# A change to a kernel

A Trainium2 kernel in Tile. Each change is traced through the code before it is run; then its result is given, and at the end why.

## The reference

~~~python
import math
import jax, jax.numpy as jnp
from jax import lax
import numpy as np
D_MODEL = 2048
BATCH = 1
SEQ = 1024
DEPTH = 1
PLE_DIM = 256
ATTN_WIDTH = D_MODEL // 2
POOL_WIDTH = D_MODEL - ATTN_WIDTH
HEAD_DIM = 64
N_HEADS = ATTN_WIDTH // HEAD_DIM
N_KV_HEADS = max(1, N_HEADS // 8)
KV_GROUP = N_HEADS // N_KV_HEADS
WINDOW = 128
BLOCK = WINDOW
POOL_WINDOWS = (2, 4, 8, 16)
N_POOL_GROUPS = len(POOL_WINDOWS)
POOL_GROUP_DIM = POOL_WIDTH // N_POOL_GROUPS
REL_BUCKETS = 32
REL_MAX_DIST = 128
LN_EPS = 1e-5
DEEPNORM_ALPHA = (2.0 * DEPTH) ** 0.25
DEEPNORM_BETA = (8.0 * DEPTH) ** -0.25
Q_COLS = N_HEADS * HEAD_DIM
KV_COLS = N_KV_HEADS * HEAD_DIM
SPLIT_SIZES = (Q_COLS, KV_COLS, KV_COLS, ATTN_WIDTH, POOL_WIDTH, POOL_WIDTH)
SPLIT_POINTS = tuple(int(c) for c in np.cumsum(SPLIT_SIZES)[:-1])
IN_COLS = int(sum(SPLIT_SIZES))
kernel_name = "hymba_swa_sink_pool_deepnorm"
def t5_causal_bucket(dist):
    max_exact = REL_BUCKETS // 2
    d = jnp.maximum(dist, 0)
    d_f = jnp.maximum(d, 1).astype(jnp.float32)
    large = max_exact + (jnp.log(d_f / max_exact) / math.log(REL_MAX_DIST / max_exact)
                         * (REL_BUCKETS - max_exact)).astype(jnp.int32)
    large = jnp.minimum(large, REL_BUCKETS - 1)
    return jnp.where(d < max_exact, d, large)
def band_geometry():
    qq = jnp.arange(BLOCK)[:, None]
    kk = jnp.arange(2 * BLOCK)[None, :]
    dist = qq + BLOCK - kk
    in_window = (dist >= 0) & (dist < WINDOW)
    return dist, in_window
def layer_norm(x, gain, bias):
    xf = x.astype(jnp.float32)
    mu = jnp.mean(xf, axis=-1, keepdims=True)
    var = jnp.mean(jnp.square(xf - mu), axis=-1, keepdims=True)
    y = (xf - mu) * lax.rsqrt(var + LN_EPS)
    return (y * gain.astype(jnp.float32) + bias.astype(jnp.float32)).astype(x.dtype)
def banded_sink_attention(q, k, v, sinks, bias_hqk, valid):
    B, S, _ = q.shape
    nblk = S // BLOCK
    qb = q.reshape(B, nblk, BLOCK, N_KV_HEADS, KV_GROUP, HEAD_DIM)
    pad = ((0, 0), (BLOCK, 0), (0, 0))
    kp = jnp.pad(k, pad).reshape(B, nblk + 1, BLOCK, N_KV_HEADS, HEAD_DIM)
    vp = jnp.pad(v, pad).reshape(B, nblk + 1, BLOCK, N_KV_HEADS, HEAD_DIM)
    kb = jnp.concatenate([kp[:, :-1], kp[:, 1:]], axis=2)
    vb = jnp.concatenate([vp[:, :-1], vp[:, 1:]], axis=2)
    scale = 1.0 / math.sqrt(HEAD_DIM)
    scores = jnp.einsum('bnqhgd,bnkhd->bnhgqk', qb, kb).astype(jnp.float32) * scale
    scores = scores + bias_hqk[None, None]
    scores = jnp.where(valid[None, :, None, None], scores, -1e30)
    s_sink = sinks.astype(jnp.float32).reshape(N_KV_HEADS, KV_GROUP)[None, None, :, :, None, None]
    m = jnp.maximum(jnp.max(scores, axis=-1, keepdims=True), s_sink)
    e = jnp.exp(scores - m)
    denom = jnp.sum(e, axis=-1, keepdims=True) + jnp.exp(s_sink - m)
    probs = (e / denom).astype(v.dtype)
    out = jnp.einsum('bnhgqk,bnkhd->bnqhgd', probs, vb)
    return out.reshape(B, S, N_HEADS * HEAD_DIM)
def multiscale_pool(u, w_pool, pool_scale):
    B, S, _ = u.shape
    ug = u.reshape(B, S, N_POOL_GROUPS, POOL_GROUP_DIM).astype(jnp.float32)
    cs = jnp.cumsum(ug, axis=1)
    t = jnp.arange(S)
    means = []
    for g, w in enumerate(POOL_WINDOWS):
        c = cs[:, :, g]
        lagged = jnp.pad(c[:, :S - w], ((0, 0), (w, 0), (0, 0)))
        count = jnp.minimum(t + 1, w).astype(jnp.float32)[None, :, None]
        means.append((c - lagged) / count)
    pooled = jnp.stack(means, axis=2)
    diff = (pooled - ug).astype(u.dtype)
    mixed = jnp.einsum('bsgc,gcd->bsgd', diff, w_pool)
    return mixed.reshape(B, S, POOL_WIDTH) * pool_scale
def hybrid_layer(x, p_i, w_in, b_in, w_out, sinks, w_pool, pool_scale, w_ple, w_gate_ple,
                 ln_gain, ln_bias, bias_hqk, valid):
    h = jnp.einsum('bsd,dc->bsc', x, w_in) + b_in
    q, k, v, g_attn, u_pool, g_pool = jnp.split(h, SPLIT_POINTS, axis=-1)
    a = banded_sink_attention(q, k, v, sinks, bias_hqk, valid) * jax.nn.silu(g_attn)
    b = multiscale_pool(u_pool, w_pool, pool_scale) * jax.nn.silu(g_pool)
    mix = jnp.einsum('bsc,cd->bsd', jnp.concatenate([a, b], axis=-1), w_out)
    ple = jax.nn.sigmoid(jnp.einsum('bsd,de->bse', x, w_gate_ple)) * jnp.einsum('bsp,pd->bsd', p_i, w_ple)
    return layer_norm(DEEPNORM_ALPHA * x + mix + ple, ln_gain, ln_bias)
def setup_inputs(seed: int = 0) -> dict:
    key = jax.random.key(seed)
    ks = jax.random.split(key, 14)
    f32 = jnp.float32
    x = jax.random.normal(ks[0], (BATCH, SEQ, D_MODEL), f32)
    p = jax.random.normal(ks[1], (DEPTH, BATCH, SEQ, PLE_DIM), f32)
    w_in = jax.random.normal(ks[2], (DEPTH, D_MODEL, IN_COLS), f32) * D_MODEL ** -0.5
    b_in = jax.random.normal(ks[3], (DEPTH, IN_COLS), f32) * 0.02
    w_out = jax.random.normal(ks[4], (DEPTH, D_MODEL, D_MODEL), f32) * (D_MODEL ** -0.5 * DEEPNORM_BETA)
    attn_sinks = jax.random.normal(ks[5], (DEPTH, N_HEADS), f32) * 0.5
    rel_bias = jax.random.normal(ks[6], (REL_BUCKETS, N_HEADS), f32) * 0.1
    w_pool = jax.random.normal(ks[7], (DEPTH, N_POOL_GROUPS, POOL_GROUP_DIM, POOL_GROUP_DIM), f32) * POOL_GROUP_DIM ** -0.5
    pool_scale = 1.0 + 0.1 * jax.random.normal(ks[8], (DEPTH, POOL_WIDTH), f32)
    w_ple = jax.random.normal(ks[9], (DEPTH, PLE_DIM, D_MODEL), f32) * PLE_DIM ** -0.5
    w_gate_ple = jax.random.normal(ks[10], (DEPTH, D_MODEL, D_MODEL), f32) * D_MODEL ** -0.5
    ln_gain = 1.0 + 0.02 * jax.random.normal(ks[11], (DEPTH, D_MODEL), f32)
    ln_bias = 0.02 * jax.random.normal(ks[12], (DEPTH, D_MODEL), f32)
    return {"x": x, "p": p, "w_in": w_in, "b_in": b_in, "w_out": w_out,
            "attn_sinks": attn_sinks, "rel_bias": rel_bias, "w_pool": w_pool,
            "pool_scale": pool_scale, "w_ple": w_ple, "w_gate_ple": w_gate_ple,
            "ln_gain": ln_gain, "ln_bias": ln_bias}
def reference(x, p, w_in, b_in, w_out, attn_sinks, rel_bias, w_pool, pool_scale, w_ple,
              w_gate_ple, ln_gain, ln_bias):
    S = x.shape[1]
    nblk = S // BLOCK
    dist, in_window = band_geometry()
    bias_hqk = jnp.transpose(rel_bias[t5_causal_bucket(dist)], (2, 0, 1)).astype(jnp.float32)
    bias_hqk = bias_hqk.reshape(N_KV_HEADS, KV_GROUP, BLOCK, 2 * BLOCK)
    k_pos = (jnp.arange(nblk) * BLOCK - BLOCK)[:, None, None] + jnp.arange(2 * BLOCK)[None, None, :]
    valid = in_window[None] & (k_pos >= 0)
    for i in range(DEPTH):
        x = hybrid_layer(x, p[i], w_in[i], b_in[i], w_out[i], attn_sinks[i], w_pool[i],
                         pool_scale[i], w_ple[i], w_gate_ple[i], ln_gain[i], ln_bias[i],
                         bias_hqk, valid)
    return x
_drawn_inputs = setup_inputs
def setup_inputs(seed=0):
    import zlib
    import numpy as np
    out = dict(_drawn_inputs(seed))
    spreads = {}
    factors = {'b_in': 8.0,
     'attn_sinks': 61.315,
     'rel_bias': 26.333,
     'pool_scale': 3.58,
     'ln_gain': 8.44,
     'ln_bias': 8.442}
    for name, (base, spread) in spreads.items():
        noise = np.random.default_rng([zlib.crc32(name.encode()), seed]).standard_normal(out[name].shape)
        drawn = base * np.exp(spread * noise) if base else spread * noise
        out[name] = __import__('jax').numpy.asarray(drawn.astype(out[name].dtype))
    for name, factor in factors.items():
        out[name] = (out[name] * factor).astype(out[name].dtype)
    return out
~~~

## The kernel

This version passes the check below. Parts that the changes do not touch are left out, as marked.

~~~python
from contextlib import ExitStack
import numpy as np
import concourse.bass as bass
import concourse.tile as tile
from concourse import mybir
from concourse.masks import make_identity
F32 = mybir.dt.float32
F32R = mybir.dt.float32r
AF = mybir.ActivationFunctionType
ALU = mybir.AluOpType
PSUM = bass.MemoryType.PSUM
DRAM = bass.MemoryType.DRAM
P = 128
T = 512
H = 4 * P
D = 2048
NB = 16
ALPHA = 2.0 ** 0.25
EPS = 1e-5
NEG = -1e30
Q0, KB, VB, GA0, U0, GP0 = 0, 8, 9, 10, 18, 26
C_BIN, C_PS, C_G, C_B, C_SINK, C_HEAD, C_N = 0, 34, 42, 58, 74, 138, 202
UNITS = {"p1": "b11", "p2": "b21", "p6": "t2", "p5": "t1", "p7": "t3", "p3": "b22", "p4": "t4"}
ALONE = ("p1", "p2", "p6", "p5", "p7", "p3", "p4")
BESIDE = ("p1", "p2", "p5", "p6", "p7", "p3", "p4")
PLAIN = ("a11", "a12", "a21", "a22")
BANKS = ("qa", "qb"), ("qa", "qb"), ("sc", "sc")
F1, F2 = 768, 256
RAWS = 5
EARLY = (0, 1, 6, 7)
POOL_MIX = {3: 13, 2: 14, 1: 13}
class Job:
    def __init__(self, w, b0, b1, half, first, done, tokens=2 * T, plain=False, ahead=None):
        self.ahead, self.filled, self.mean, self.apart, self.wait = ahead, False, False, False, 4
        self.w, self.b, self.half, self.first, self.done = w, (b0, b1), half, first, done
        self.tokens, self.plain = tokens, plain
class Layer:
    def __init__(self, ctx, tc, x, p, win, wgate, wout, wple, wpool, cst, rel, out):
# ... lines 39 to 43 left out
        self.ps = self.pool("ps", 1, space=PSUM)
# ... lines 45 to 55 left out
        self.cst = self.fix.tile([P, C_N], F32, name="cst")
# ... lines 57 to 63 left out
    def pool(self, n, b, ctx=None, **k):
        return (ctx or self.ctx).enter_context(self.tc.tile_pool(name=n, bufs=b, **k))
    def work_pool(self, n, b, ctx):
        return self.pool(n, b, ctx, side="right", reuse_waits="tile")
    def name(self, s):
        self.n += 1
        return f"{s}_{self.n}"
    def tile(self, pool, shape, tag, dt=F32, **k):
        return pool.tile(list(shape), dt, name=self.name(tag), tag=tag, **k)
    def slot(self, dt=F32):
        return self.tile(self.slots, [P, self.slot_n], "s", dt)
    def extra(self, dt=F32):
        return self.tile(self.extras, [P, T], "e", dt)
    def bank(self, tag, bufs, shape=(P, T)):
        return self.tile(self.ps, shape, tag, bufs=bufs)
    def scratch(self, s):
        n = self.name(s)
        return self.dram.tile([P, 2 * T], F32, name=n, tag=n)
    def c(self, i, n=1):
        return self.cst[:, i : i + n]
    def tt(self, out, a, b, op, eng=None):
        return (eng or self.nc.vector).tensor_tensor(out=out, in0=a, in1=b, op=op)
    def ident_act(self, out, a, bias=0.0, scale=1.0):
        self.nc.scalar.activation(out, a, AF.Identity, bias=bias, scale=scale)
    def lo(self, out, a, hi):
        return self.tt(out, a, hi.bitcast(F32), ALU.subtract)
    def mark(self, engine, ins):
        self.latest[engine] = ins.ins
        return ins
    def load(self, out, src):
        self.nc.sync.dma_start(out=out, in_=src)
        return out
    def aside(self, out, src):
        self.nc.gpsimd.dma_start(out=out, in_=src)
    def fetch(self, src, extra=False):
        s = self.extra() if extra else self.slot()
        return self.load(s[:, : src.shape[-1]], src)
    def split(self, src, extra=False):
        n = src.shape[-1]
        hi, lo = ((self.extra if extra else self.slot)(F32R)[:, :n] for _ in range(2))
        self.nc.scalar.copy(out=hi, in_=src)
        self.lo(lo, src, hi)
        return hi, lo
    def after(self, n, fn):
        self.todo.setdefault(self.clock + n, []).append(fn)
    def tick(self):
        self.clock += 1
        for fn in self.todo.pop(self.clock, []):
            fn()
    def later(self, n, fn):
        def run():
            with ExitStack() as ctx:
                for ins in self.latest.values():
                    ctx.enter_context(self.tc.issue_after(ins))
                fn()
        self.after(n, run)
    def drain(self):
        while self.todo:
            self.tick()
    def mm3(self, ps, w, x, start, stop):
        (wh, wl), (xh, xl) = w, x
        mm = self.nc.tensor.matmul
        mm(ps, wh, xh, start=start, stop=False, skip_group_check=True)
        mm(ps, wh, xl, start=False, stop=False, skip_group_check=True)
        return mm(ps, wl, xh, start=False, stop=stop, skip_group_check=True)
    def add(self, *jobs):
        order = PLAIN if jobs[0].plain else ALONE if len(jobs) == 1 else BESIDE
        self.groups.append((jobs, order))
        self.seq += [(j, o) for o in order for j in jobs]
    def feed_raw(self, until=None):
        while self.to_feed:
            job, i = self.to_feed[0]
            if self.ring[-RAWS] not in self.freed and (until is None or (until, 1) in self.ring):
                return
            self.to_feed.pop(0)
            t = self.tile(self.rp, [P, 2 * H], "raw")
            self.raw.setdefault(job, []).append(t)
            self.load(t, job.w[job.b[i], job.half])
            self.ring.append((job, i))
    def three_sums(self, job):
        r0, r1 = self.raw[job]
        a11, a21, a22 = r0[:, :H], r1[:, :H], r1[:, H:]
        s1 = self.s1[job] = self.tile(self.sp, [P, H], "s1")
        self.tt(s1, a21, a22, ALU.add)
        self.tt(a21, a11, a21, ALU.subtract)
        self.tt(a11, s1, a11, ALU.subtract)
    def make_unit(self, i):
# ... lines 151 to 167 left out
        hi, lo = self.tile(self.wp, [P, H], "wh", F32R), self.tile(self.wp, [P, H], "wl", F32R)
# ... lines 169 to 176 left out
    def units_to(self, n):
        while self.n_split < min(n, len(self.seq)):
            self.make_unit(self.n_split)
            self.n_split += 1
    def take(self):
        i = self.n_used
        self.n_used += 1
        self.units_to(i + 4)
        return self.unit.pop(i)
    def split_unit(self, u, src):
        hi, lo = self.x_set[u] = tuple(self.tile(self.xp[u], [P, 4, self.F], f"{u}{s}", F32R) for s in "hl")
        i = 0
        for r in src:
            cast = self.split_part(u, i, r)
            i += r.shape[1] if len(r.shape) == 3 else 1
        return cast if src else None
    def split_part(self, u, i, r):
        h, l = (t[:, i : i + r.shape[1]] if len(r.shape) == 3 else t[:, i] for t in self.x_set[u])
        cast = self.copy(h, r)
        self.lo(l, r, h)
        return cast
    def two(self):
        return self.tile(self.twos, [P, 2, self.F], "two")
# ... lines 200 to 202 left out
        def fetch(u, part=None):
            h, k = int(u[2]) - 1, 2 * (int(u[1]) - 1)
            if not part:
                r[u] = [self.two() for _ in range(2)]
            for i, t in enumerate(r[u]):
                src = get(h, k + i)
                if part is None:
                    (by or (nc.sync if first else nc.scalar)).dma_start(out=t, in_=src)
                elif i == 0 and part < 2:
                    self.load(t[:, part], src[:, part])
                elif i == 1 and part == 2:
                    self.load(t, src)
        def sub(u, a, b, place):
            out = []
            for k in range(2):
                o = r[place][k] if place else self.two()
                self.tt(o, r[a][k], r[b][k], ALU.subtract)
                if keep:
                    self.load(keep[u][k], o)
                out.append(o)
            r[u] = out
        split = lambda u: self.split_unit(u, r[u])
        def begin():
            self.F = F
            if first:
                first(fetch, r)
                return
            for i, u in enumerate(("b11", "b21", "b12", "b22")):
                self.later(1 + 2 * i, lambda u=u: fetch(u))
        def s0():
            if not first:
                split("b11")
        def s1():
            cast = split("b21")
            if first:
                self.gather_behind.append(cast.ins)
            sub("t1", "b12", "b11", "b11")
        def s2():
            split("t1")
            if first:
                self.later(2, lambda: sub("t2", "b22", "t1", None))
            else:
                sub("t2", "b22", "t1", None if keep else "t1")
        def s3():
            split("t2")
            sub("t3", "b22", "b12", "b12")
        def s4():
            split("t3")
            sub("t4", "b21", "t2", "b21")
# ... lines 252 to 254 left out
        def fetch(i):
            if i < 7:
                u = UNITS[BESIDE[i]]
                h, k = int(u[2:] or 1) - 1, 2 * (int(u[1]) - 1)
                r[u] = []
                for n in range(2):
                    src = keep[u][n] if u in keep else get(h, k + n)
                    r[u] += [self.fetch(src[:, m]) for m in range(2)]
# ... lines 263 to 268 left out
            def rest():
                for n in range(2, 4):
                    self.split_part(u, n, pieces[n])
                fetch(i + 3)
# ... lines 273 to 276 left out
        def begin():
            self.F = T
            self.after(6, lambda: fetch(0))
            self.after(9, lambda: fetch(1))
            self.after(12, lambda: fetch(2))
# ... lines 282 to 285 left out
        def make(second):
            b11, b12, b21, b22 = r
            if second:
                self.tt(b22, b22, b11, ALU.subtract)
                self.tt(b21, b21, b22, ALU.subtract)
            else:
                self.tt(b11, b12, b11, ALU.subtract)
                self.tt(b12, b22, b12, ALU.subtract)
            for u, t in (("t2", b22), ("t4", b21)) if second else (("t1", b11), ("t3", b12)):
                self.aside(keep[u][i][:, m], t)
# ... lines 296 to 300 left out
        def fetch(i):
            if i < 7:
                u = UNITS[BESIDE[i]]
                h, k = int(u[2:] or 1) - 1, 2 * (int(u[1]) - 1)
                r[u] = [self.load(self.two(), keep[u][n] if u in keep else get(h, k + n)) for n in range(2)]
        def step(i):
            u = UNITS[BESIDE[i]]
            self.split_unit(u, r.pop(u))
            fetch(i + 2)
        def begin():
            self.F = T
            self.after(5, lambda: fetch(0))
            self.after(7, lambda: fetch(1))
        return [begin] + [lambda i=i: step(i) for i in range(7)]
    def gather(self, dst, ps, first):
        if first:
            with ExitStack() as behind:
                if self.gather_behind:
                    behind.enter_context(self.tc.issue_after(self.gather_behind.pop()))
                self.mark("ACT", self.nc.scalar.copy(out=dst, in_=ps))
        else:
            self.mark("DVE", self.tt(dst, dst, ps, ALU.add))
    def add_to(self, dst, ps, first):
        self.gather(dst, ps, False)
    def finished(self, job, i, t):
        if job.first is None or job.filled:
            job.done(job.b[i], t)
            return
        self.nc.gpsimd.dma_start(out=t, in_=job.first(job.b[i]), accum_op=ALU.add)
        if job.ahead:
            job.ahead(job.b[i])
        self.later(job.wait + (i if job.apart else 0), lambda: job.done(job.b[i], t))
# ... lines 333 to 352 left out
    def product(self, job, o, s):
# ... lines 354 to 360 left out
        ps = s["p5" if o == "p3" else o if o in s else "p1"]
        mean = {"p1": 0, "p5": n}.get(o) if job.mean else None
        with self.in_turn("PE"):
            for k in range(4):
                f = slice(k * P, (k + 1) * P)
                mm = self.mm3(ps, (wh[:, f], wl[:, f]), (xh[:, k], xl[:, k]), k == 0 and o in s, k == 3 and mean is None)
        if self.turn.get("PE"):
            self.turn["PE"] = mm.ins
        if mean is not None:
            mm = self.less_mean(ps, mean)
        self.mark("PE", mm)
        into = self.add_to if s["filled"] else self.gather
        if o in ("p1", "p2"):
            into(c11, ps, o == "p1")
        elif o == "p5":
            into(c22, ps, True)
        elif o == "p6":
            into(c12, ps, True)
        elif o == "p7":
            into(c22, ps, False)
        elif o == "p3":
            into(c12, ps, False)
        else:
            into(c21, ps, True)
            for i, t in enumerate(s["out"]):
                self.finished(job, i, t)
    def run_plain(self, g):
        nc = self.nc
        (job,), order = self.groups[g]
        for i in range(2):
            ps = self.bank(BANKS[0][i], 2)[:, :F2]
            final = job.mean and i
            for u in range(2):
                wh, wl = self.take()
                for k in range(4):
                    f = slice(k * P, (k + 1) * P)
                    mm = self.mm3(ps, (wh[:, f], wl[:, f]), self.x_plain(4 * u + k), u + k == 0, False)
                if final and not u:
                    t = self.new_part(job.b[i])
                    nc.tensor.matmul(ps, self.ident, t, start=False, stop=False, skip_group_check=True)
                if u:
                    mm = self.less_mean(ps, F1)
                self.mark("PE", mm)
                self.feed_raw()
                if u and final:
# ... lines 406 to 412 left out
    def k_build(self, g, src):
        nc = self.nc
        s, o = slice(64 * g, 64 * g + 64), slice(64 - 64 * g, 128 - 64 * g)
        if not self.kk:
            self.kk = [self.tile(self.kv, [P, 2 * T], f"k{i}", F32R) for i in "hl"]
# ... lines 418 to 425 left out
    def v_build(self, g, src):
        nc = self.nc
        def build(h):
            vf = src[h]
            ps = self.bank(*((("tr", 1), ("sc", 2))[h != g]), (P, 4, 2, 64))
            for i in range(4):
                nc.tensor.transpose(ps[:, i].rearrange("p g d -> p (g d)"), vf[:, i * P : (i + 1) * P], self.ident)
            v = self.vv[h] = self.tile(self.kv, [P, 4, P], f"v{h}", F32R)
            d = self.vd[h] = self.tile(self.kv, [P, 3 + h, P], f"d{h}", F32R)
# ... lines 435 to 441 left out
        def differ(h, s, v32, d32, d, at):
            if h:
                self.tt(d32[:, 0], self.vv[0][:, 3, 0:64].bitcast(F32), v32[:, 0], ALU.subtract)
                self.tt(d32[:, 0], d32[:, 0], self.vv[0][:, 3, 64:128].bitcast(F32), ALU.add)
            self.tt(d32[:, 1:4], v32[:, 0:3], v32[:, 1:4], ALU.subtract)
            nc.scalar.copy(out=d[:, :, 0:64], in_=d32[:, at])
            self.lo(d[:, :, 64:128], d32[:, at], d[:, :, 0:64])
# ... lines 449 to 451 left out
    def queries(self, j, c):
        self.ident_act(c, c, self.b8[:, j : j + 1], 0.125)
        self.load(self.qd[j], c.rearrange("p h t -> p (h t)"))
    def heads(self, h, j, half, by):
        nc, g = self.nc, j // 4
        st = self.tile(self.sm, [P, 64], "st")
# ... lines 458 to 463 left out
        def begin():
            f = slice(h * T + 256 * half, h * T + 256 * half + 256)
            q = self.slot()[:, :T]
            rq.append(q)
            for i in range(2):
                self.load(two(q)[:, i], self.qd[j + i][:, f])
        def masks():
            for i in range(2):
                bias.append(self.slot()[:, :T].rearrange("p (e k) -> p e k", e=2))
                self.load(bias[i], self.rel[j + i])
        def split():
            q = rq[0]
            qs.extend([self.slot(F32R), self.slot(F32R)])
            a, b = slice(0, 64), slice(64, 128)
            nc.scalar.copy(out=qs[0][a, :T], in_=q[a, :T])
            self.lo(qs[0][b, :T], q[a, :T], qs[0][a, :T])
            nc.scalar.copy(out=qs[1][b, :T], in_=q[b, :T])
            self.lo(qs[1][a, :T], q[b, :T], qs[1][b, :T])
        def score(n, i):
# ... lines 483 to 486 left out
            for e in range(2):
                q = qs[e][:, 256 * i + n * P : 256 * i + n * P + P]
                for k, kk in enumerate(self.kk):
                    nc.tensor.matmul(ps[:, e, z:], q, kk[:, keys], start=k == 0, stop=k == 1)
            for e in range(2):
                c = 4 * n + 2 * i + e
# ... lines 493 to 495 left out
        def shift(n):
            f = slice(4 * n, 4 * n + 4)
            sink = self.c(C_SINK + 8 * j, 16).rearrange("p (i b e) -> p i b e", i=2, b=4)[:, :, block(n)]
            nc.vector.tensor_scalar(out=neg[:, f], in0=mx[:, f], scalar1=-1.0, scalar2=None, op0=ALU.mult)
            self.tt(sk[:, f].rearrange("p (i e) -> p i e", i=2), sink, neg[:, f].rearrange("p (i e) -> p i e", i=2), ALU.add)
            nc.scalar.activation(sk[:, f], sk[:, f], AF.Exp)
        def softmax(n, i):
            s, z = sc[n, i], P if none(n) else 0
            f = slice(4 * n + 2 * i, 4 * n + 2 * i + 2)
            for e in range(2):
                c = f.start + e
                nc.scalar.activation(s[:, e, z:], s[:, e, z:], AF.Exp, bias=neg[:, c : c + 1], accum_out=den[:, c : c + 1])
            self.tt(den[:, f], den[:, f], sk[:, f], ALU.add)
            nc.vector.reciprocal(out=rec[:, f], in_=den[:, f])
            if not z:
                self.tt(s[:, :, P:], s[:, :, 0:P], s[:, :, P:], ALU.add, nc.gpsimd)
        def share(n, i):
            cur = sc[n, i][:, :, P:]
            for e in range(2):
                c = 4 * n + 2 * i + e
                nc.scalar.activation(cur[:, e], cur[:, e], AF.Copy, scale=rec[:, c : c + 1])
        def trans(n):
            ps = self.bank("tr", 1)
            for i in range(2):
                for e in range(2):
                    o = (2 * i + e) * P
                    nc.tensor.transpose(ps[:, o : o + P], sc[n, i][:, e, P:], self.ident)
            hi, lo = pt[n] = [self.slot(F32R)[:, :T] for _ in range(2)]
            nc.scalar.copy(out=hi, in_=ps)
# ... lines 525 to 530 left out
        def value(n):
# ... lines 532 to 535 left out
            for i, (w, t) in enumerate(ms):
                nc.tensor.matmul(ps, w, t, start=i == 0, stop=i == len(ms) - 1)
            if not pre:
                pre.append(two(self.slot()[:, :T]))
# ... lines 540 to 556 left out
            for i in range(2):
                self.after(10 + 4 * n, lambda n=n, i=i: softmax(n, i))
                self.later(12 + 4 * n, lambda n=n, i=i: share(n, i))
            self.after(by + 10 + (by - 4) * n, lambda n=n: value(n))
    def gate_ahead(self, j):
        self.got["ga", j] = [self.fetch(self.pre[j][:, h * T : h * T + T]) for h in range(2)]
    def gate_attn(self, j, c, soon):
        nc = self.nc
        nc.scalar.activation(c, c, AF.Silu, bias=self.c(C_BIN + GA0 + j))
        for h, pre in enumerate(self.got.pop(("ga", j))):
            self.tt(c[:, h], pre, c[:, h], ALU.mult)
        store = lambda by: by(self.cc[j // 2][:, j % 2], c.rearrange("p h t -> p (h t)"))
        if soon:
            self.after(1, lambda: store(self.load))
        else:
            store(self.aside)
    def gate_pool(self, j, c):
        nc = self.nc
        nc.scalar.activation(c, c, AF.Silu, bias=self.c(C_BIN + GP0 + j))
        self.load(self.sgp[j], c.rearrange("p h t -> p (h t)"))
    def pool_u(self, j, c):
        g = j // 2
        self.ident_act(c, c, self.c(C_BIN + U0 + j))
        if j % 2 == 0:
            self.pool_first = [self.slot() for _ in range(2)]
            self.nc.gpsimd.memset(self.pool_first[0][:, 0:16], 0.0)
            self.nc.scalar.copy(out=self.pool_first[1][:, 0:16], in_=c[:, 0, T - 16 :])
            for h in range(2):
                self.nc.scalar.copy(out=self.pool_first[h][:, 16:], in_=c[:, h])
        self.load(self.ud[j], c.rearrange("p h t -> p (h t)"))
        if j % 2 == 0:
            return
        self.diff[j - 1], self.diff[j] = [None, None], [None, None]
        begin = max(0, self.pool_free - self.clock)
        n = 0
        for k in range(4):
            todo = self.window(j - 1 + k // 2, k % 2, k)
            if k == 2:
                n = max(n, 2 * (6 - begin))
            if k > 1:
                self.after(max(1, begin + n // 2 - 4), todo.pop(0))
            for op in todo:
                self.later(begin + n // 2 + 1, op)
                n += 1
        end = begin + (n + 1) // 2 + 1
        self.pool_free = self.clock + end
        f = slice((g % 2) * T, (g % 2) * T + T)
        at = max(end, POOL_MIX.get(g, 0))
        self.after(at - 6, lambda: self.got.update({("wp", g): self.fetch(self.wpool[g // 2][:, f])}))
        self.later(at - 1, lambda: self.got.update({("wp", g): self.split(self.got["wp", g])}))
        self.after(at - 4, lambda: self.got.update({("sg", g): [[self.fetch(self.sgp[2 * g + e][:, h * T : h * T + T]) for e in range(2)] for h in range(2)]}))
        self.later(at + 1, lambda: self.mix(g))
    def window(self, j, h, k):
        nc, g = self.nc, j // 2
        w = 2 << g
        s = {"u": None}
        ops = []
        def fetch():
            u = s["u"] = self.slot()
            if h:
                self.load(u, self.ud[j][:, T - 16 : 2 * T])
            else:
                nc.gpsimd.memset(u[:, 0:16], 0.0)
                self.load(u[:, 16:], self.ud[j][:, 0:T])
        def double(d, begun):
            cur = s.get("cur", s["u"])
            nxt = s["cur"] = self.slot()
            f = 16 if 2 * d == w else begun
            self.tt(nxt[:, f:], cur[:, f:], cur[:, f - d : T + 16 - d], ALU.add)
            if 2 * d == w and h == 0:
                self.tt(nxt[:, 16 : 16 + 16], nxt[:, 16 : 16 + 16], self.c(C_HEAD + 16 * g, 16), ALU.mult, nc.gpsimd)
        def less():
            cur = s["cur"]
            extra = k < 3
            nc.vector.scalar_tensor_tensor(out=cur[:, 16:], in0=cur[:, 16:], scalar=1.0 / w, in1=s["u"][:, 16:],
                                           op0=ALU.mult, op1=ALU.subtract)
            s["hi"], s["lo"] = ((self.extra if extra else self.slot)(F32R)[:, :T] for _ in range(2))
            nc.scalar.copy(out=s["hi"], in_=cur[:, 16:])
        def low():
            self.lo(s["lo"], s["cur"][:, 16:], s["hi"])
            self.diff[j][h] = (s["hi"], s["lo"])
        if k > 1:
            ops.append(fetch)
        else:
            s["u"] = self.pool_first[k]
        d, begun = 1, 1
        while d < w:
            ops.append(lambda d=d, begun=begun: double(d, begun))
            d *= 2
            begun += d
        return ops + [less, low]
    def mix(self, g):
        nc = self.nc
        wh, wl = (t.rearrange("p (k d) -> p k d", k=2) for t in self.got.pop(("wp", g)))
        gates = self.got.pop(("sg", g))
        for h in range(2):
            for e in range(2):
                ps = self.bank("sc", 2)
                for k in range(2):
                    s = slice(e * P, (e + 1) * P)
                    self.mm3(ps, (wh[:, k, s], wl[:, k, s]), self.diff[2 * g + k][h], k == 0, k == 1)
                j = 2 * g + e
                sg = gates[h][e]
                nc.vector.scalar_tensor_tensor(out=sg, in0=ps, scalar=self.c(C_PS + j), in1=sg, op0=ALU.mult, op1=ALU.mult)
                self.aside(self.cc[4 + j // 2][:, j % 2, h * T : h * T + T], sg)
    def in_turn(self, eng):
        ctx = ExitStack()
        if self.turn.get(eng):
            ctx.enter_context(self.tc.issue_after(self.turn[eng]))
        return ctx
    def copy(self, out, a):
        with self.in_turn("ACT"):
            ins = self.nc.scalar.copy(out=out, in_=a)
        if self.turn.get("ACT"):
            self.turn["ACT"] = ins.ins
        return ins
    def ple_load(self, i):
        self.ple_raw[i] = self.load(self.two(), self.wple[i].rearrange("p (b t) -> p b t", b=2))
    def ple_inputs(self):
        first = self.ple_raw[0] = self.two()
        w = self.wple[0].rearrange("p (b t) -> p b t", b=2)
        self.load(first[:, 0], w[:, 0])
        p = [self.two() for _ in range(2)]
        for h in range(2):
            for k in range(2):
                self.load(p[h][:, k], self.p[h][:, k])
            if not h:
                self.load(first[:, 1], w[:, 1])
        return p
    def ple_begin(self, p):
        part = lambda u, s, dt: self.tile(self.xp[u], [P, 4, T], f"{u}{s}", dt)
        self.ple_w = [part("t3", s, F32R) for s in "hl"]
        self.ple_p = [part("t4", s, F32R) for s in "hl"]
        out = [part("b22", s, F32R).bitcast(F32) for s in "hl"]
        self.ple_out = [t[:, 2 * i : 2 * i + 2] for t in out for i in range(2)]
        self.ple_split(0)
        for h in range(2):
            for k in range(2):
                hi, lo = (t[:, 2 * h + k] for t in self.ple_p)
                self.nc.scalar.copy(out=hi, in_=p[h][:, k])
                self.lo(lo, p[h][:, k], hi)
            if not h:
                self.ple_split(1)
    def ple_split(self, n):
        i = EARLY[n]
        raw = self.ple_raw[i // 2][:, i % 2]
        hi, lo = (t[:, n] for t in self.ple_w)
        self.nc.scalar.copy(out=hi, in_=raw)
        self.lo(lo, raw, hi)
    def ple_half(self, n, h, tags):
        i = EARLY[n]
        w = [t[:, n].rearrange("p (b k m) -> p b k m", b=2, k=2) for t in self.ple_w]
        ps = [self.bank(*tag) for tag in tags]
        with self.in_turn("PE"):
            for k in range(2):
                for b in range(2):
                    mm = self.mm3(ps[b], tuple(t[:, b, k] for t in w), tuple(t[:, 2 * h + k] for t in self.ple_p), k == 0, k == 1)
        self.turn["PE"] = mm.ins
        for b in range(2):
            out = self.copy(self.ple_out[(2 * n + b) % 4][:, h], ps[b])
        if n < 2:
            self.turn["ACT"] = out.ins
        for b in range(2):
            if h:
                self.aside(self.ple[2 * i + b], self.ple_out[(2 * n + b) % 4].rearrange("p h t -> p (h t)"))
        return out.ins
    def embed_in(self, r=None):
        if not r:
            r = []
            for i in range(4):
                self.after(1 + 2 * i, lambda i=i: r.append(self.fetch(self.p[i // 2][:, i % 2])))
            self.later(9, lambda: self.embed_in(r))
            return
        self.pp = {}
        for h in range(2):
            for k in range(2):
                r_ = r[2 * h + k]
                hi, lo = ((self.extra if 4 * h + 2 * k + i < 6 else self.slot)(F32R)[:, :T] for i in range(2))
                self.nc.scalar.copy(out=hi, in_=r_)
                self.lo(lo, r_, hi)
                self.pp[h, k] = (hi, lo)
    def embed_w(self, i):
        def make(r):
            self.we[i] = [t.rearrange("p (b k m) -> p b k m", b=2, k=2) for t in self.split(r)]
        if i not in EARLY:
            r = self.fetch(self.wple[i // 2][:, (i % 2) * T : (i % 2) * T + T])
            self.later(4, lambda: make(r))
    def embed(self, j, c):
        nc = self.nc
        nc.scalar.activation(c, c, AF.Sigmoid)
        x = self.got.pop(("x", j))
        ple = self.got.pop(("ple", j), None)
        def rest(h):
            if ple:
                ps = ple[h]
            else:
                ps = self.bank("sc", 2)
                for k in range(2):
                    self.mm3(ps, tuple(t[:, j % 2, k] for t in self.we[j // 2]), self.pp[h, k], k == 0, k == 1)
            self.tt(c[:, h], c[:, h], ps, ALU.mult)
            nc.vector.scalar_tensor_tensor(out=c[:, h], in0=x[h], scalar=ALPHA, in1=c[:, h], op0=ALU.mult, op1=ALU.add)
            if h:
                self.load(self.r[j], c.rearrange("p h t -> p (h t)"))
        for h in range(2):
            self.later(1 + 2 * (j % 2) + (h if ple else 1), lambda h=h: rest(h))
        if j % 2 and not ple:
            self.after(1, lambda: self.embed_w(j // 2 + 1))
    def embed_ahead(self, j):
        self.got["x", j] = [self.fetch(self.xb(h, j)) for h in range(2)]
        if j // 2 in EARLY:
            self.got["ple", j] = [self.fetch(self.ple[j][:, h * T : h * T + T]) for h in range(2)]
    def xb(self, h, k):
        return self.x[h, k // 2][:, k % 2]
    def centre_weights(self, at, by):
        nc = self.nc
        cells = [(b, h) for b in range(NB) for h in range(2)]
        sums = self.fix.tile([P, 8, NB], F32, name="wsum")
        mean = self.fix.tile([P, 8], F32, name="wmean")
        now, cws = [], [self.cw, self.cw2]
        def fetch(b, h):
            cws.append(cws.pop(0))
            now.insert(0, self.load(self.tile(cws[0], [P, H], "cw"), self.wout[b, 0][:, h * H : h * H + H]))
        def add_up(b, h):
            k = now.pop().rearrange("p (k m) -> p k m", k=4)
            nc.vector.reduce_sum(sums[:, 4 * h : 4 * h + 4, b : b + 1], k, axis=mybir.AxisListType.X)
        def take_mean():
            nc.vector.reduce_sum(mean.rearrange("p (k b) -> p k b", b=1), sums, axis=mybir.AxisListType.X)
            nc.vector.tensor_scalar(out=mean, in0=mean, scalar1=1.0 / D, scalar2=None, op0=ALU.mult)
        def centre(b, h):
            w = now.pop()
            k = w.rearrange("p (k m) -> p k m", k=4)
            m = mean[:, 4 * h : 4 * h + 4].rearrange("p (k m) -> p k m", m=1).broadcast_to([P, 4, P])
            self.tt(k, k, m, ALU.subtract)
            self.load(self.wc[b, 0][:, h * H : h * H + H], w)
        for step in (add_up, centre):
            for c in cells:
                self.after(at, lambda c=c: fetch(*c))
                self.later(at + 3, lambda c=c, step=step: step(*c))
                at += by if step is centre and c[0] % 3 else 2
            if step is add_up:
                self.later(at + 2, take_mean)
                at += 2
    def split_total(self, total, w, cut):
        self.nc.gpsimd.memset(w.bitcast(F32), 1.0 / 64)
        self.total_parts = []
        for i, e in cut:
            hi, lo = (self.tile(self.twos, [P, 2, F1 // 2], "two", F32R).rearrange("p h t -> p (h t)")[:, : e - i] for _ in range(2))
            self.nc.scalar.copy(out=hi, in_=total[:, i:e])
            self.lo(lo, total[:, i:e], hi)
            self.total_parts.append((slice(i, e), (hi, lo)))
    def mean_to_subtract(self, total, w):
        nc = self.nc
        h = F1 // 2
        for f, pieces in self.total_parts:
            ps = self.bank("sc", 2)
            for i, t in enumerate(pieces):
                nc.tensor.matmul(ps, w, t, start=i == 0, stop=i == 1)
            nc.scalar.activation(total[:, f], ps, AF.Copy, scale=-64.0 / D)
        step = self.one["new"]("q")[:, :h]
        self.tt(step, total[:, h:F1], total[:, :h], ALU.subtract)
        self.z, self.w64, self.total = {}, w, total
        a, b = slice(0, 64), slice(64, P)
        zs = [self.tile(self.twos, [P, 2, h], "two", F32R).rearrange("p h t -> p (h t)") for _ in range(2)]
        hi = self.one["new"]("hi")
        for at, src in ((0, total[:, :h]), (h, step), (F1, total[:, F1:])):
            n = src.shape[-1]
            z = self.z[at] = zs[at // F1][:, at % F1 : at % F1 + n]
            nc.scalar.copy(out=hi[b, :n], in_=src[b])
            nc.scalar.copy(out=z[a], in_=src[a])
            self.tt(z[b], src[b], hi[b, :n].bitcast(F32), ALU.subtract)
    def less_mean(self, ps, k):
        return self.nc.tensor.matmul(ps, self.w64, self.z[k], start=False, stop=True, skip_group_check=True)
    def norm_begin(self, n, at, new):
        return dict(n=n, at=at, new=new, d={}, parts=[], cut=[(i, min(i + T, n)) for i in range(0, n, T)])
    def norm_square(self, L, j, d, wait=1):
        L["d"][j] = d
        last = len(L["d"]) == NB
        q = L["new"]("sq" if not L["parts"] else "q")
        self.nc.scalar.activation(q, d, AF.Square)
        if not L["parts"] or (last and not L["at"] == 0):
            L["parts"].append(q)
        else:
            self.later(wait, lambda: self.tt(L["parts"][0], L["parts"][0], q, ALU.add))
    def norm_sums(self, sums, a, first, last):
        for b in range(a.shape[-1] // P):
            self.nc.tensor.matmul(sums[:, b : b + 1], a[:, b * P : (b + 1) * P], self.ones, start=first and b == 0, stop=last,
                                  skip_group_check=True)
    def norm_scale(self, L, wait=0):
        nc, n = self.nc, L["n"] // P
        st = self.tile(self.sm, [P, 64], "st")
        var, rstd = st[:, :n], st[:, 32 : 32 + n]
        sums = self.bank("pv", 1, (P, 16))
        for i, a in enumerate(L["parts"]):
            self.norm_sums(sums, a, i == 0, i == len(L["parts"]) - 1)
        nc.vector.tensor_scalar(out=var, in0=sums[:, :n], scalar1=1.0 / D, scalar2=EPS, op0=ALU.mult, op1=ALU.add)
        self.tt(rstd, var, self.mhalf[:, :n], ALU.pow, nc.gpsimd)
        each = [rstd[:, b : b + 1].broadcast_to([P, P]) for b in range(n)]
        if wait:
            L["a"] = L["parts"][0]
            def spread():
                for i, e in L["cut"]:
                    ps = self.bank("sc", 2)[:, : e - i]
                    for b in range(i // P, e // P):
                        nc.tensor.matmul(ps[:, b * P - i : b * P - i + P], each[b], self.ident, start=b * P == i, stop=True, skip_group_check=True)
                    nc.scalar.copy(out=L["a"][:, i:e], in_=ps)
            self.later(wait, spread)
        else:
            L["a"] = self.bank("sc", 2)[:, : L["n"]]
            for b in range(n):
                nc.tensor.matmul(L["a"][:, b * P : b * P + P], each[b], self.ident, start=b == 0, stop=True, skip_group_check=True)
    def norm_out(self, L, j):
        d = L["d"].pop(j)
        self.tt(d, d, L["a"], ALU.mult)
        self.ident_act(d, d, self.c(C_B + j), self.c(C_G + j))
        for i, e in L["cut"]:
            h, f = divmod(L["at"] + i, T)
            (self.aside if j < NB - 2 else self.load)(self.out[h, j][:, f : f + e - i], d[:, i:e])
# ... lines 874 to 891 left out
    def run(self):
        nc, tc, fix = self.nc, self.tc, self.fix
        self.cw = self.pool("cw", 1)
        warm = nc.const_aps.tensor(1.0, (P, 256), mybir.dt.bfloat16)
        wps = self.bank("tr", 1)[:, :256]
        for i in range(18):
            nc.tensor.matmul(wps, warm[:, :P], warm, start=True, stop=True)
        hid = [self.scratch("h") for _ in range(34)]
        gat = [self.scratch("g") for _ in range(NB)]
# ... lines 901 to 911 left out
        self.cc = [self.dram.tile([P, 2, 2 * T], F32, name=f"cc{i}", tag=f"cc{i}") for i in range(8)]
        kept = {u: [self.dram.tile([P, 2, T], F32, name=f"{u}{k}", tag=f"{u}{k}") for k in range(2)] for u in ("t1", "t2", "t3", "t4")}
        kept_pool = {u: [self.dram.tile([P, 2, T], F32, name=f"p{u}{k}", tag=f"p{u}{k}") for k in range(2)] for u in ("t1", "t2", "t3", "t4")}
# ... lines 915 to 924 left out
        def keep(where):
            return lambda b, c: self.load(where[b], flat(c))
        def kept_part(where):
            return lambda b: halves(where[b])
        def finish(b, c):
            if b in (KB, VB):
                self.aside(kvd[b], flat(c))
            else:
                self.queries(b - Q0, c)
        def consume(w):
            def done(b, c):
                if w is wgate:
                    self.embed(b, c)
                elif b >= GP0:
                    self.gate_pool(b - GP0, c)
                elif b >= U0:
                    self.pool_u(b - U0, c)
                else:
                    self.gate_attn(b - GA0, c, b in s3[-4].b + s3[-3].b)
            return done
        def jobs(todo, half, first, done, tokens=2 * T, ahead=None):
            return [Job(w, b0, b1, half, first(w), done(w), tokens, ahead=ahead) for w, b0, b1 in todo]
# ... lines 947 to 953 left out
        for j in s3[-2:]:
            j.apart = True
        mixed = [(wout, *p) for p in pairs(0, 8)]
        centred = [(self.wc, *p) for p in pairs(4, 6) + pairs(0, 2)]
        s4 = jobs(mixed, 1, lambda w: kept_part(self.r), lambda w: lambda b, c: self.co_done(b, c))
        s5 = jobs(centred, 0, lambda w: lambda b: co[b][:, :F1].rearrange("p (h t) -> p h t", h=2), lambda w: lambda b, c: self.first_done(b, c), F1)
        for j in s5[2:]:
            j.mean = True
        for j in s5[-2:]:
            j.filled = True
        s6 = [Job(w, b0, b1, 0, None, lambda b, c: self.second_done(b, c), F2, plain=True) for w, b0, b1 in centred]
        s6[-1].mean = True
        for j in s4[-2:] + s5[:-2]:
            j.wait = 6
        for j in s2[:5]:
            j.wait = 5
        for j in s5[:2]:
            j.apart = True
        s5[1].wait = 7
        self.add(*s1[:3])
# ... lines 974 to 991 left out
        def part_of_six(b):
            six.append(six.pop(0))
            return self.tile(six[-1], [P, 2, T], "part")
# ... lines 995 to 998 left out
        for job in s1[:3]:
            self.raw[job] = [self.tile(self.rp if job is not s1[2] or i else r1, [P, 2 * H], "raw") for i in range(2)]
# ... lines 1001 to 1003 left out
        def piece(job, t, f):
            self.load(self.raw[job][t][:, f], job.w[job.b[t], job.half][:, f])
        lo, up, all_ = slice(0, H), slice(H, 2 * H), slice(0, 2 * H)
        def first(fetch, r):
            ple_p = self.ple_inputs()
            fetch("b11", 0)
            piece(s1[0], 0, lo)
# ... lines 1011 to 1024 left out
            self.load(self.cst, self.cst_src)
            self.ple_begin(ple_p)
            self.ple_half(0, 0, (("tr", 1), ("pv", 1)))
            self.ple_half(1, 0, (("qa", 2), ("qa", 2)))
# ... lines 1029 to 1044 left out
        def early(*at):
            if at == (2, 1):
                self.turn.pop("ACT")
            if at in turn:
                out = self.ple_half(*turn[at], (("tr", 1), ("pv", 1)))
                if at == (2, 0):
                    self.turn["ACT"] = out
            elif at == (1, 0):
                self.ple_split(2)
                self.ple_split(3)
        self.run_group(0, steps, before=early)
        self.turn.clear()
        self.ident = fix.tile([P, P], F32, name="ident")
        make_identity(nc, self.ident)
        self.ones = fix.tile([P, 1], F32, name="ones")
        nc.gpsimd.memset(self.ones, 1.0)
        self.mhalf = fix.tile([P, 8], F32, name="mhalf")
        nc.gpsimd.memset(self.mhalf, -0.5)
        self.b8 = fix.tile([P, 8], F32, name="b8")
# ... lines 1064 to 1071 left out
        self.new_part = lambda b: self.tile(pp, [P, 2, T], "part")
# ... lines 1073 to 1076 left out
        def build_kv(b, build, group, halves=(0, 1)):
            src = {h: self.slot()[:, :T] for h in halves}
            for h in halves:
                self.aside(src[h], kvd[b][:, h * T : h * T + T])
            self.later(2, lambda: build(group, src))
# ... lines 1082 to 1133 left out
        def co_done(b, c):
            self.aside(co[b], flat(c))
            if b == 0:
                csum.append(self.tile(d0, [P, 2 * T], "csum", bufs=1))
                nc.scalar.copy(out=csum[0], in_=flat(c))
            else:
                self.tt(csum[0], csum[0], flat(c), ALU.add)
        self.co_done = co_done
        tail = ExitStack()
        def renew(i):
            u = UNITS[BESIDE[i]]
            operand[u].close()
            self.xp[u] = self.work_pool(f"y_{u}", 1, tail)
            make_attended[i]()
# ... lines 1148 to 1163 left out
        def new_d(b):
            if b in filled:
                return filled[b]
            i = len(turn)
            turn.append(b)
            if i < 4 or i >= 10:
                return self.tile(d0 if i < 4 else d2, [P, 2, half], "d")
            return flat(part_of_six(b))[:, :F1].rearrange("p (h t) -> p h t", h=2)
        for b in range(4):
            filled[b] = self.tile(d2, [P, 2, half], "d")
# ... lines 1174 to 1178 left out
        w64 = self.tile(d0, [P, P], "w64", F32R, bufs=1)
# ... lines 1180 to 1182 left out
        one = self.one = self.norm_begin(F1, 0, lambda kind: self.tile(lns, [P, F1], "sq" if kind == "sq" else "q", F32R if kind == "hi" else F32,
                                                                       bufs=1 if kind == "sq" else 2))
        def first_done(b, c):
            if 4 <= b < 8:
                self.tt(flat(c), flat(c), csum[0][:, :F1], ALU.add)
            self.norm_square(one, b, flat(c))
        self.first_done = first_done
        hi, lo = [], []
        def last_operand(k):
            if k % 2 == 0:
                for t, s in ((hi, "h"), (lo, "l")):
                    u = ("b11", "b21")[k // 2]
                    t.append(self.tile(self.xp[u], [P, 4, half], f"{u}{s}", F32R).rearrange("p k t -> p (k t)"))
            f = slice((k % 2) * 2 * F2, (k % 2) * 2 * F2 + 2 * F2)
            h, l = (t[k // 2][:, f].rearrange("p (k t) -> p k t", k=2) for t in (hi, lo))
            nc.scalar.copy(out=h, in_=rest_x[k])
            self.lo(l, rest_x[k], h)
# ... lines 1200 to 1204 left out
        g += n5
        self.x_plain = lambda k: tuple(t[k // 4][:, (k % 4) * F2 : (k % 4) * F2 + F2] for t in (hi, lo))
        cells, self.cells = [], []
        def cell():
            if not cells:
                u = ("t1h", "t1l", "t2h", "t2l")[cell.n]
                t = self.tile(self.xp[u[:2]], [P, 4, half], u).rearrange("p k t -> p (k t)")
                self.cells.append(t)
                cells.extend(t[:, i * F2 : i * F2 + F2] for i in range(6))
                cell.n += 1
            return cells.pop(0)
# ... lines 1216 to 1222 left out
        def new(kind):
            if kind == "q":
                qs.append(qs.pop(0))
                return qs[-1]
            return cell()
# ... lines 1228 to 1241 left out
def _bucket(d):
    large = 16 + (np.log(np.float32(max(d, 1)) / np.float32(16)) / np.float32(np.log(8.0)) * np.float32(16)).astype(np.int32)
    return d if d < 16 else min(int(large), 31)
def _blocks(w):
    return np.ascontiguousarray(w.reshape(2, 8, P, -1, P).transpose(3, 0, 2, 1, 4)).reshape(-1, 2, P, 1024)
# ... lines 1247 to 1268 left out
def build(nc, tc, a, out):
    with ExitStack() as ctx:
        Layer(ctx, tc, a["x"], a["p"], a["win"], a["wgate"], a["wout"], a["wple"], a["wpool"], a["cst"], a["rel"], out).run()
def kernel(**inputs):
    import concourse.bacc as _bacc
    from concourse.bass_utils import run_bass_kernel_spmd as _run
    arrays = _layout(**{k: np.asarray(v) for k, v in inputs.items()})
    nc = _bacc.Bacc("TRN2", target_bir_lowering=False, num_devices=1, dynamic_dma_scratch_size=1024)
    a = {k: nc.dram_tensor(f"in_{k}", v.shape, F32, kind="ExternalInput").ap() for k, v in arrays.items()}
    out = nc.dram_tensor("out_0", (2, NB, P, T), F32, kind="ExternalOutput").ap()
    with tile.TileContext(nc) as tc:
        build(nc, tc, a, out)
    r = _run(nc, [{f"in_{k}": v for k, v in arrays.items()}], core_ids=[0])
    o = r.results[0]["out_0"]
    return np.ascontiguousarray(o.transpose(0, 3, 1, 2)).reshape(1, 1024, D)
~~~

## The check

Each version is built for the chip and then run in the instruction-level simulator with its race detector on. The run must end, and the outputs must be finite and agree with the reference within bounds. A version can fail by a data race, a semaphore race, a deadlock, NaN or inf, wrong values, a read of memory that it has not written, or a refusal by the build. The simulator fills memory that was never written with NaN and refuses most reads of bytes that still belong to an earlier tile. Tile gives a tile its slot at its first write; tiles of one tag take their slots in the order in which the code first writes them, while other ready work may be reordered; a deadlock over slots is found when the kernel is built.

## Change 1, to the kernel above

~~~diff
--- before.py
+++ after.py
@@ -709,8 +709,10 @@
         ps = [self.bank(*tag) for tag in tags]
         with self.in_turn("PE"):
             for k in range(2):
-                for b in range(2):
-                    mm = self.mm3(ps[b], tuple(t[:, b, k] for t in w), tuple(t[:, 2 * h + k] for t in self.ple_p), k == 0, k == 1)
+                for i, j in ((0, 0), (1, 0), (0, 1)):
+                    for b in range(2):
+                        mm = self.nc.tensor.matmul(ps[b], w[i][:, b, k], self.ple_p[j][:, 2 * h + k], start=k + i + j == 0,
+                                                   stop=k + j == 2, skip_group_check=True)
         self.turn["PE"] = mm.ins
         for b in range(2):
             out = self.copy(self.ple_out[(2 * n + b) % 4][:, h], ps[b])
~~~

### Trace

1. The diff has one hunk, in `ple_half`. The loop `for k / for b: self.mm3(...)` becomes `for k / for (i, j) in ((0,0),(1,0),(0,1)) / for b`, with the matmul issued directly. It touches the two PSUM tiles `ps[0]`, `ps[1]` (in the printed calls, tags "tr"/"pv", or "qa" twice), the weights `w[i][:, b, k]`, the moving operands `self.ple_p[j][:, 2 * h + k]`, the start and stop flags, and `mm`, which feeds `self.turn["PE"]`. No tile, tag or shape changes.

2. Which products are formed? `mm3` unpacks `(wh, wl), (xh, xl)` and issues wh·xh, wh·xl, wl·xh. The new pairs are (0,0) = wh·xh, (1,0) = wl·xh, (0,1) = wh·xl. `w` is the list over `self.ple_w`, built "for s in "hl"", so index 0 is high and 1 is low; `ple_p` is built the same way. The same three products appear, with the last two exchanged. The sum differs only in fp32 rounding order.

3. Are the operand views the same? Before, `tuple(t[:, b, k] for t in w)` gave w[0][:, b, k] and w[1][:, b, k], each [128, 128] from `"p (b k m) -> p b k m"` with b=2, k=2, m=128. Now `w[i][:, b, k]` is the same slice. `self.ple_p[j][:, 2 * h + k]` is [128, 512], F32R, the earlier moving operand. Output is [128, 512] fp32 = 2048 bytes, one bank. The operands stay legal.

4. Does `start` fall once per bank? `start=k + i + j == 0` parses as `(k + i + j) == 0`, since addition binds tighter than comparison. At k=0: (0,0) gives 0, true; (1,0) gives 1, false; (0,1) gives 1, false. At k=1 the sums are 1, 2, 2, all false. So each of b=0 and b=1 gets one start, on its first matmul. The first trip writes `ps[0]` then `ps[1]`, both with start.

5. Does `stop` fall on the last matmul? `k + j == 2` needs k=1 and j=1, which is only the pair (0,1) at k=1, the last pair in the order. For k=0 the values are 0, 0, 1; for k=1 they are 1, 1, 2. Each bank is stopped once, on its sixth matmul. The Trainium skill's PSUM page also says the last-matmul flag has no observable effect on hardware; the builder's view is satisfied either way.

6. Can interleaving banks make one start clear the other's bits? Formerly three matmuls went to bank b=0 and then three to b=1, with both groups open across k; now they alternate singly. The PSUM page says a first matmul clears bits over its own 2 KiB bank and the written quadrants only. In the printed calls, `ps` comes from `self.bank("tr", 1)` and `self.bank("pv", 1)`, or from two separate "qa" tiles with bufs=2. Each tile fills one bank at [128, 512] fp32, so the starts reach different banks. Closed by `ps = [self.bank(*tag) for tag in tags]`.

7. Can slot order deadlock? First writes were `ps[0]` then `ps[1]`; the new order still writes `ps[0]` first and `ps[1]` second, now one matmul later instead of three. For "qa" both slots are wanted by the same half before the copies; that held before, since k=1 of b=0 came after k=0 of b=1. The copies that release the tiles come after the loop in both versions. No cycle is added.

8. Does `mm` still name the last matmul? `mm` is rebound in every trip and ends at k=1, (0,1), b=1, writing `ps[1]`. `mm3` returned an instruction wrapper, and `nc.tensor.matmul` returns the same kind, as `mm3` ends `return mm(...)`. `self.turn["PE"] = mm.ins` works. The variables `i`, `j` now shadow: `i = EARLY[n]` is set at the top, and the loop rebinds `i`.

9. Where is `i` read after the loop? The store is `self.aside(self.ple[2 * i + b], ...)`, under `if h`. The loop's last pair is (0, 1), so `i` is left at 0. Loop variables of a plain `for` leak, unlike those in a comprehension. So for every n with h=1, the store goes to `self.ple[0]` and `self.ple[1]`. EARLY = (0, 1, 6, 7): n=0 should store 0, 1 and does; n=1 should store 2, 3; n=2 should store 12, 13; n=3 should store 14, 15. All go to 0 and 1.

10. What reads the others? `embed_ahead(j)`: `if j // 2 in EARLY` fetches `self.ple[j]`, for j in 0..3 and 12..15. Blocks 2, 3, 12..15 then have no writer in the printed code. `self.ple`'s allocation is in left-out lines; with `scratch` tiles in the DRAM pool each has its own tag, so the tiles are never written. A fetch of such a tile either is refused as an unwritten read or brings in NaN. Blocks 0 and 1 would also hold the last half's product.

11. Ranking: arithmetic, flags and banks hold. The leaked `i` is certain on every schedule. The first symptom is the fetch in `embed_ahead` of `self.ple[2]` or another unwritten block, forecast as a read of memory never written; NaN on the way and wrong values in blocks 0 and 1 come behind it.

Verdict before the run: it reads memory that it has not written, or goes out of bounds (chance of passing: 3 in 100).

### Result

The version produced NaN or inf.

~~~text
NonfiniteError: ple_102_198 has 65536 nan elements, 100%
~~~

## Trying a fix

Step 9 found the fault: the loop's `i` ends at 0, so every `self.aside` goes to `self.ple[0]` or `self.ple[1]`. The message's `ple_102_198`, with 65536 NaN elements or 100%, equals one [128, 512] fetch in `embed_ahead`, likely of a block never written, as step 10 expected. The loop variable needs another name.

~~~diff
--- before.py
+++ after.py
@@ -710,8 +710,8 @@
         with self.in_turn("PE"):
             for k in range(2):
-                for i, j in ((0, 0), (1, 0), (0, 1)):
+                for a, c in ((0, 0), (1, 0), (0, 1)):
                     for b in range(2):
-                        mm = self.nc.tensor.matmul(ps[b], w[i][:, b, k], self.ple_p[j][:, 2 * h + k], start=k + i + j == 0,
-                                                   stop=k + j == 2, skip_group_check=True)
+                        mm = self.nc.tensor.matmul(ps[b], w[a][:, b, k], self.ple_p[c][:, 2 * h + k], start=k + a + c == 0,
+                                                   stop=k + c == 2, skip_group_check=True)
         self.turn["PE"] = mm.ins
         for b in range(2):
~~~

With `a` and `c` in the loop, `i` stays `EARLY[n]`, so the stores reach blocks 0 to 3 and 12 to 15 again, each once at h=1. Neither new name is used elsewhere in `ple_half`. The products, the single start and the last stop per bank are kept. The remaining risk is the alternation of two banks with `issue_after` holding all twelve matmuls; each waits only on the earlier PE instruction, so no cycle is expected. Chance of passing: 95 in 100.

The patched version passed the check.

The run confirms that freeing `i` cures the fault; the change's matmul order stays and nothing is given up. The patched version was not run on a chip. "every `self.aside`" holds only for the one inside `ple_half`. "each waits only on the earlier PE instruction" is false: the matmuls also wait for the splits that write `self.ple_w` and `self.ple_p`, and for their banks.

## Why change 1 failed

The deciding rule is Python scoping, seen in the code: a plain `for` target is a local of the function and keeps its last value after the loop. Before the change, the loops of `ple_half` bound only `k` and `b`, so `i = EARLY[n]` reached the store intact.

By the code a chip would be harmed too (not run): the gate would multiply stale DRAM contents, and blocks 0 and 1 would be overwritten with other blocks' products.

The trace in hindsight. The forecast reached the real cause: step 9 decided it, by following `i` past the loop to the store, and step 10 followed the missing writes to `embed_ahead`. Step 10 left open whether the fetch "either is refused as an unwritten read or brings in NaN"; the message settles that it shows as NaN.

The further effect on blocks 0 and 1 is absent from the patched version, where `i` survives. The recounts of start, stop and block numbers hold. Step 10's "with `scratch` tiles in the DRAM pool" rested on left-out lines.

To carry over. When an edit inside a function adds plain loop variables, check whether each name was bound earlier and is read after the loop, especially as an index into a store's destination.
